# A change to a kernel

A Trainium2 kernel in raw Bass. Each change is traced through the code before it is run; then its result is given, and at the end why.

## The inputs

From the reference program:

~~~python
D_MODEL = 1024
BATCH = 1
SEQ = 512
DEPTH = 2
N_MIXERS = 2
HEAD_DIM_A = 64
DIL_GROUPS = ((128, 1), (512, 4), (2048, 16))
HEADS_PER_GROUP_A = 6
N_HEADS_A = HEADS_PER_GROUP_A * len(DIL_GROUPS)
WIDTH_A = N_HEADS_A * HEAD_DIM_A
N_BUCKETS = 32
T5_MAX_DISTANCE = 1024
N_HEADS_B = 16
QK_NOPE_DIM = 64
QK_ROPE_DIM = 32
V_HEAD_DIM = 64
Q_LORA_RANK = 256
KV_LORA_RANK = 128
WIDTH_B = N_HEADS_B * V_HEAD_DIM
IN_B = Q_LORA_RANK + KV_LORA_RANK + QK_ROPE_DIM + WIDTH_B
ROPE_THETA = 10000.0
Q_BLOCK = 128
DEPTH_A = (DEPTH + N_MIXERS - 1) // N_MIXERS
DEPTH_B = DEPTH // N_MIXERS
DEEPNORM_ALPHA = (2.0 * DEPTH) ** 0.25
DEEPNORM_BETA = (8.0 * DEPTH) ** -0.25
LN_EPS = 1e-5
RMS_EPS = 1e-6
NEG_INF = -1e30
N_META = 16
D_RNN = D_MODEL
LRU_HEADS = 16
LRU_HEAD_DIM = D_RNN // LRU_HEADS
CONV_A = 4
LRU_C = 8.0
D_CONV = D_MODEL
CONV_B = 3
N_GROUPS = 4
EXPERTS_PER_GROUP = 8
N_EXPERTS = N_GROUPS * EXPERTS_PER_GROUP
TOP_K = 2
D_EXPERT = D_MODEL // 2
BLK = 128
def setup_inputs(seed=0):
    out = dict(first_inputs(seed))
    for name, value in second_inputs(seed + 1).items():
        if name != "x":
            out[name + "_2"] = value
    return out
def setup_inputs(seed=0):
    import zlib
    import numpy as np
    out = dict(_drawn_inputs(seed))
    spreads = {}
    factors = {'c': 2.848,
     'rel_bias': 8.0,
     'ada_b': 8.0,
     'a_w_in': 4.845,
     'a_w_out': 6.33,
     'b_w_in': 2.958,
     'b_q_norm': 8.0,
     'b_w_uq': 8.0,
     'b_kv_norm': 8.0,
     'b_w_out': 2.967,
     'lru_conv_b_2': 3.353,
     'lru_b_a_2': 41.419,
     'lru_b_i_2': 21.352,
     'moe_b_group_2': 5.532,
     'moe_b_expert_2': 17.858}
    for name, (base, spread) in spreads.items():
        noise = np.random.default_rng([zlib.crc32(name.encode()), seed]).standard_normal(out[name].shape)
        drawn = base * np.exp(spread * noise) if base else spread * noise
        out[name] = __import__('jax').numpy.asarray(drawn.astype(out[name].dtype))
    for name, factor in factors.items():
        out[name] = (out[name] * factor).astype(out[name].dtype)
    return out
~~~

## The kernel

This version passes the check below. Parts that the changes do not touch are left out, as marked.

~~~python
from collections import deque
from contextlib import ExitStack
import numpy as np
import concourse.bass as bass
from concourse import mybir
F32 = mybir.dt.float32
BF16 = mybir.dt.bfloat16
I32 = mybir.dt.int32
U32 = mybir.dt.uint32
ALU = mybir.AluOpType
ACT = mybir.ActivationFunctionType
AX = mybir.AxisListType
P = 128
D = 1024
DC = D // P
S = 512
# ... lines 17 to 20 left out
HPG = 6
# ... lines 22 to 33 left out
SCALE_B = float(QW) ** -0.5
NE = 32
# ... lines 36 to 39 left out
CAP = 64
HEAVY = 7
FIXED = 2
NBS = NE + HEAVY
NPR = (NBS + 1) // 2
NOVER = 16
NBLK = NBS + NOVER
EMPTY = 1 << 12
# ... lines 48 to 65 left out
        step = dil // 4 if g == 2 else 1
# ... lines 67 to 106 left out
STREAM = plan_slabs()
TURN = {k: n for n, k in enumerate(STREAM)}
def place_slabs():
    slot, use, prev, last, ring_at = [], [], [], {}, 0
# ... lines 111 to 123 left out
        last[s] = n
# ... lines 125 to 150 left out
    after = [[order[i - 1]] if i else [] for i in range(len(order))]
# ... lines 152 to 205 left out
def build(nc, a, out):
    with ExitStack() as ctx:
        def sb(name, shape, dt=F32):
            return ctx.enter_context(nc.sbuf_tensor(name, shape, dt))
        def sem(name):
            return ctx.enter_context(nc.semaphore(name))
# ... lines 212 to 217 left out
        before = sb("before", [P, P], BF16)
# ... lines 219 to 232 left out
        slot_tok = arena[:, 24784:24784 + NBLK].bitcast(I32)
        half_id = arena[:, 24848:24848 + NBLK].bitcast(I32)
        pair_tok = arena[:, 24904:24904 + NPR].bitcast(I32)
        row_cols = arena[:, 24924:24924 + 4 * DC].rearrange("p (l i c) -> p l i c", l=2, i=2)
# ... lines 237 to 242 left out
        ps = ctx.enter_context(nc.psum_tensor("ps", [P, 8, 512], F32))
        def at(o, n):
            return arena[:, o:o + n]
        X = at(0, 5 * D).rearrange("p (t d) -> p t d", d=D)
        HT = at(6144, DC * TM).rearrange("p (c t) -> p c t", t=TM)
        R0 = 10368
        M0 = R0 + 1920
# ... lines 250 to 294 left out
        xeT = [at(M0 + 2048 + 1024 * i, 1024).rearrange("p (c t) -> p c t", t=P) for i in range(2)]
        zg = [at(M0 + 4096 + 256 * i, 256) for i in range(2)]
        hs = [at(M0 + 4608 + 256 * i, 256) for i in range(2)]
        hb = [at(M0 + 5120 + 256 * i, 256).rearrange("p (c h t) -> p h c t", c=2, h=2) for i in range(2)]
        yo = [at(M0 + 5632 + 512 * i, 512) for i in range(2)]
        yin = [at(R0 + 2 * D * i, 2 * D).rearrange("p (k d) -> p k d", k=2) for i in range(5)]
# ... lines 301 to 303 left out
        RT = M0 + 4224
# ... lines 305 to 308 left out
        ohb = at(RT + 800, 80).bitcast(BF16).rearrange("p (t n) -> p t n", n=NE)
# ... lines 310 to 320 left out
        place_i = at(25184 + 3 * NE, 20).bitcast(I32)
        rank = at(25184 + 4 * NE, NE)
        slot_of = at(M0 + 20, 10).rearrange("p (t k) -> p t k", k=2)
        place = at(M0, 10 * 2)
# ... lines 325 to 331 stand in the diff
        assign_no = at(R0 + 15160, 10)
        part_no = at(R0 + 15170, 1)
        ovf = at(RT + 1250, NOVER + 1)
        prow = at(R0, P)
# ... lines 336 to 340 left out
        meta_x = X[:, 4, :]
        squared = at(6144, D)
# ... lines 343 to 346 left out
        x1_d = dram("x1_rows", [S, D])
        h_d = [dram(f"h_rows{l}", [(TM, S)[l], D]) for l in range(2)]
        ya_d = [dram(f"assignment_rows{l}", [2 * (TM, S)[l], D]) for l in range(2)]
# ... lines 350 to 354 left out
        consts_in, numbers_set, hot_ready = sem("consts_in"), sem("numbers_set"), sem("hot_ready")
# ... lines 356 to 360 left out
        vec_own, act_own = sem("vec_own"), sem("act_own")
# ... lines 362 to 371 left out
        lnp_in, row_cols_in = sem("lnp_in"), sem("row_cols_in")
# ... lines 373 to 378 left out
        fac_in, fac_exp = sem("fac_in"), sem("fac_exp")
        s_ready, root_ready = sem("s_ready"), sem("root_ready")
        lam_a, lam_b = sem("lam_a"), sem("lam_b")
        rw_in, h_out = sem("rw_in"), sem("h_out")
# ... lines 383 to 389 stand in the diff
        yo_sent = [sem(f"yo_sent{i}") for i in range(2)]
        yin_in = [sem(f"yin_in{t}") for t in range(5)]
        alpha_done, scale_ready = sem("alpha_done"), sem("scale_ready")
# ... lines 393 to 399 left out
        def bank(name):
            return 2 * (JOB[name] % 2)
        def tokens(tile):
            return slice(0, META) if tile == 4 else slice(META + P * tile, META + P * (tile + 1))
        def rows_of(tile):
            return META if tile == 4 else P
# ... lines 406 to 425 left out
            g, b = LN0 + 8 * (k - 1) + c, LN0 + 40 + 8 * (k - 1) + c
            return cols[:, g:g + 1], cols[:, b:b + 1]
        def turned_whole(k, t):
# ... lines 429 to 434 stand in the diff
            return ps[:, 4 + 2 * (n % 2) + h, :]
        def done(eng, name):
            eng.wait_ge(proj_done, JOB[name] + 1)
# ... lines 438 to 441 left out
        def spread(ap, at_dim, n):
            dims = [list(x) for x in ap.ap]
            return bass.AP(ap.tensor, ap.offset, dims[:at_dim] + [[0, n]] + dims[at_dim:])
# ... lines 445 to 453 left out
        def load_params(eng, which):
            for name, src in which:
                eng.dma_start(prow[PROWS[name]:PROWS[name] + src.shape[0], :], src).then_inc(prow_in, 16)
        block = ctx.enter_context(nc.Block())
        def consumed(turn):
# ... lines 459 to 462 left out
            last = {
# ... lines 464 to 510 left out
        def expert_slab(turn, w):
            return shaped(turn, DC, FE) if w < 2 else shaped(turn, 2, 2 * D)
        def landed(eng, turn):
            eng.wait_ge(slab_landed[SLOT[turn]], 16 * USE[turn])
        def SENT(l, par):
            return 16 * ((NBS * (l + 1) + 1 - par) // 2)
        @block.sync
        def _(sp):
            def dense(turn):
                if PREV[turn] is not None:
                    sp.wait_ge(*consumed(PREV[turn]))
                src = source(*STREAM[turn])
                sp.dma_start(shaped(turn, src.shape[1], src.shape[2]), src).then_inc(slab_landed[SLOT[turn]], 16)
            def experts(l):
                chosen, first = {}, TURN[("expert", l, (0, 0))]
                for _, _, (at_, w) in expert_stream(l):
                    turn = TURN[("expert", l, (at_, w))]
                    if (at_, w) == (FIXED, 0):
                        sp.wait_ge(order_ready, l + 1)
                    if at_ < FIXED:
                        chosen[at_] = at_
                    elif w == 0:
                        chosen[at_] = sp.value_load(order_i[RANK[at_]:RANK[at_] + 1, 0:1], min_val=0, max_val=NE - 1)
                    if PREV[turn] is not None:
                        sp.wait_ge(*consumed(PREV[turn]))
                    if turn == first + RING:
                        sp.wait_ge(*((yT_ready, DC) if l == 0 else (comb_done, COMBINED[(3, 3)] + 1)))
                    if turn == first + RING + 1:
# ... lines 539 to 545 stand in the diff
                        dense(turn)
                o, base = ov[l], first + RING - 1
                sp.wait_ge(y_ready, NBS * (l + 1))
                sp.wait_ge(route_ready, l + 1)
                n_over = sp.value_load(over_i[0:1, NOVER:NOVER + 1], min_val=0, max_val=NOVER)
                with sp.If(n_over > 0):
                    for j in range(NOVER):
                        with sp.If(n_over > j):
                            if j:
                                sp.wait_ge(o["y"], j)
                            e = sp.value_load(over_i[0:1, j:j + 1], min_val=0, max_val=NE - 1)
                            for w in range(3):
                                sp.dma_start(expert_slab(base + w, w), expert_source(l, e, w)).then_inc(o["w"], 16)
                            sp.wait_ge(o["out"], 16 * (j + 1))
                        with sp.Else():
                            sp.nop()
                with sp.Else():
                    sp.nop()
                for par in range(2):
                    sp.wait_ge(yo_sent[par], SENT(l, par))
                for t in ((4, 0, 1, 2, 3), range(NT))[l]:
                    r = rows_of(t)
                    sp.dma_start(yin[t][0:r], ya_d[l][2 * P * t:2 * P * t + 2 * r, :].rearrange("(p k) d -> p k d", k=2))\
                      .then_inc(yin_in[t], 16)
            load_params(sp, PARAMS[:5])
# ... lines 571 to 573 left out
            sp.dma_start(x_first, a["x"][0].rearrange("(t p) d -> p t d", p=P)).then_inc(x_in, 16)
# ... lines 575 to 577 left out
            for t in range(5):
                sp.wait_ge(yin_in[t], 16)
# ... lines 580 to 583 left out
        def _(pe):
            count = [0]
            def begin(name, ahead=0):
                n = count[0] + ahead
                assert JOBS[n] == name, (JOBS[n], name)
                if n >= 2:
                    pe.wait_ge(proj_free[n % 2], n // 2)
                return ps[:, 2 * (n % 2), :], ps[:, 2 * (n % 2) + 1, :]
# ... lines 592 to 598 left out
            def turn_tile(k, t):
                n = TURNED[(k, t)]
                r = rows_of(t)
                src = x_first if k == 0 else X
# ... lines 603 to 905 left out
            def scores_b(u):
                h, t = unit_b(u)
                U = NUA + u
# ... lines 909 to 920 left out
            def pv_b(u, ks):
                h, t = unit_b(u)
                U = NUA + u
# ... lines 924 to 981 left out
            parts_c = [(shaped(turns[k // 4], 4, D), k % 4) for k in range(DC)]
            meta_banks = begin("metaC")
# ... lines 984 to 989 left out
            def meta_out():
                taken(pe, "metaC")
                pe.wait_ge(fold_meta_set, 1)
                b0, b1 = begin("outC_4")
                pe.matmul(b0[0:META, :], fold_meta, meta_parts[:, 0:512], start=True, stop=True).then_inc(half_out, 1)
                end(pe.matmul(b1[0:META, :], fold_meta, meta_parts[:, 512:D], start=True, stop=True))
# ... lines 996 to 1004 left out
            def route(l):
                tiles = range(5 if l == 0 else 4)
                pe.wait_ge(onehot_ready, l + 1)
                b0, _ = begin(f"ranks{l}")
# ... lines 1009 to 1019 stand in the diff
                    r = rows_of(i // 2)
                    pe.wait_ge(hot_ready, (0, 10)[l] + i + 1)
                    ins = pe.matmul(b0[:, 0:NBLK], row_hot[0:r, i, :], block_hot[0:r, i, :], start=False, stop=i == n - 1)
                end(ins)
            def turn_rows(rows, n):
                for c in range(DC):
                    o = P * (c % 4)
                    ins = pe.transpose(ps[:, c // 4, o:o + n], rows[0:n, c:D:DC], ident[0:n, 0:n])
                return ins
            def wide(w, j, rows_t, bank_):
                for k in range(DC):
                    for i in range(2):
                        ins = pe.matmul(ps[CAP * i:CAP * (i + 1), bank_, 256 * j:256 * (j + 1)], rows_t[:, k, :],
                                        w[:, k, 256 * i:256 * (i + 1)], start=k == 0, stop=k == DC - 1)
                return ins
            def turn_hidden(src, bank_):
                for c in range(2):
                    ins = pe.transpose(ps[:, bank_, P * c:P * (c + 1)], src[:, c:256:2], ident[:])
                return ins
            def down(w, hidden, bank_):
                for k in range(FC):
                    for i in range(2):
                        o = D * (k % 2) + 512 * i
                        ins = pe.matmul(ps[CAP * i:CAP * (i + 1), bank_, :], hidden[:, k // 2, k % 2, :], w[:, k // 2, o:o + 512],
                                        start=k == 0, stop=k == FC - 1)
# ... lines 1045 to 1051 stand in the diff
            def block_in(l, n):
                B = NBS * l + n
                tg, tu = (TURN[("expert", l, (BLOCKS[n][0], w))] for w in range(2))
# ... lines 1055 to 1066 stand in the diff
                B = NBS * l + n
                if B >= 2:
                    pe.wait_ge(hb_ready, B - 1)
                pe.wait_ge(hs_ready, B + 1)
                turn_hidden(hs[B % 2], 4 + B % 2).then_inc(tg_ready, 1)
            def block_out(l, n):
                B = NBS * l + n
# ... lines 1074 to 1079 left out
            def over_blocks(l):
# ... lines 1081 to 1083 left out
                with pe.If(n_over > 0):
                    for j in range(NOVER):
                        with pe.If(n_over > j):
                            pe.wait_ge(o["x"], 16 * (j + 1))
                            turn_rows(xe[0], CAP).then_inc(o["xt"], 1)
                            pe.wait_ge(o["xc"], DC * (j + 1))
                            pe.wait_ge(o["w"], 48 * (j + 1))
                            wide(expert_slab(base, 0), 0, xeT[0][:, :, 0:CAP], 2)
                            wide(expert_slab(base + 1, 1), 1, xeT[0][:, :, 0:CAP], 2).then_inc(o["g"], 1)
# ... lines 1093 to 1097 left out
                        with pe.Else():
                            pe.nop()
                with pe.Else():
                    pe.nop()
# ... lines 1102 to 1111 stand in the diff
                    block_turn(l, n)
                    if n % 2 and n + 3 < NBS:
                        turn_pair(l, (n + 3) // 2)
                block_out(l, NBS - 1)
                pe.wait_ge(yo_ready, NBS * (l + 1))
# ... lines 1117 to 1158 left out
        def job_bank(name, n=512):
            return ps[:, bank(name), 0:n]
# ... lines 1161 to 1169 left out
        def _(act):
            own = [0]
            def mark(ins):
                own[0] += 1
                ins.then_inc(act_own, 1)
            def settle():
                act.wait_ge(act_own, own[0])
            def free(ins, name):
                ins.then_inc(proj_free[JOB[name] % 2], 1)
# ... lines 1179 to 1187 left out
            act.activation(csilu[:, 0, :], cols[:, PROWS["c"]:PROWS["c"] + DC], ACT.Tanh, scale=0.5).then_inc(lam_a, 1)
# ... lines 1189 to 1192 left out
            def turn_copy(k, t):
                n = TURNED[(k, t)]
                r = rows_of(t)
                for h in range(2 if turned_whole(k, t) else 1):
                    act.wait_ge(turned, 2 * n + 1 + h)
                    src = turn_bank(n, h)
                    for c in range(4):
                        scale, bias = turn_scales(k, t, 4 * h + c)
# ... lines 1201 to 1263 left out
            def qkv_out(g, i):
# ... lines 1265 to 1268 left out
                if i < 6:
                    dst = (q_g if i < 3 else k_g)[g][:, i % 3, :]
                    src = job_bank(name)
                    if g:
                        dst, src = tiles4(dst), by_residue(src)
# ... lines 1274 to 1276 left out
            def silu_tanh(name, dst, n=512):
                done(act, name)
                act.activation(dst, job_bank(name, n), ACT.Tanh, scale=0.5).then_inc(silu_ready, 1)
            def pt_copy(U, pT):
# ... lines 1281 to 1284 left out
                act.activation(pT[U % 4][:, 0:w], ps[:, (6, 1)[U % 2], 0:w], ACT.Copy).then_inc(pt_copied, 1)
            for i in range(10):
                qkv_out(0, i)
            for u in range(NUA + 1):
                if u < NUA:
                    g, h, n = UNITS_A[u]
                    act.wait_ge(max_ready, u + 1)
                    sp = scores_sb[u % 3]
# ... lines 1293 to 1318 left out
            for c in range(3):
                done(act, f"lat_{c}")
                act.activation(sgB[:, c, :], job_bank(f"lat_{c}"), ACT.Square).then_inc(lat_sq, 1)
# ... lines 1322 to 1359 left out
            for u in range(NUB + 2):
                if u < NUB:
                    U = NUA + u
                    act.wait_ge(max_ready, U + 1)
                    act.wait_ge(pt_ready, U - 2)
                    act.activation(scores_sb[U % 3], ps[:, 4 + U % 2, :], ACT.Exp, bias=nmax[:, 4 + U % 4:5 + U % 4],
                                   scale=SCALE_B, accum_out=dsum[:, U % 4:U % 4 + 1]).then_inc(scores_read, 1)
# ... lines 1367 to 1377 left out
            def lru_decay(c):
                if c >= 2:
                    act.wait_ge(yT_ready, c - 1)
                for name, dst, hbias in ((f"ra_{c}", sT, 0), (f"ri_{c}", gx, 1)):
                    done(act, name)
                    free(act.activation(halves(dst[:, c % 2, :]), job_pair(name, 264), ACT.Tanh, scale=0.5,
                                        bias=half_b[:, hbias, c:c + 1]), name)
                taken(act, f"ra_{c}")
                mark(act.activation(root[:, c % 2, :], sT[:, c % 2, :], ACT.Tanh, scale=lamc[:, 0, c:c + 1], bias=lamc[:, 0, c:c + 1]))
                settle()
                act.activation(sT[:, c % 2, :], sT[:, c % 2, :], ACT.Exp, scale=lamc[:, 1, c:c + 1], bias=lamc[:, 1, c:c + 1])\
                   .then_inc(s_ready, 1)
                act.activation(root[:, c % 2, :], root[:, c % 2, :], ACT.Sqrt, scale=-1.0).then_inc(root_ready, 1)
            for c in range(DC):
# ... lines 1392 to 1396 left out
                act.activation(tB, tB, ACT.Tanh, scale=GELU_C).then_inc(gelu_th, 1)
# ... lines 1398 to 1400 left out
                free(act.activation(halves(upad[:, 3:TM + 3]), job_pair(f"ux_{c}", 264), ACT.Copy), f"ux_{c}")
                if c:
                    lru_decay(c - 1)
            lru_decay(7)
            done(act, "metaC")
            free(act.activation(halves(meta_parts), job_pair("metaC"), ACT.Copy), "metaC")
# ... lines 1407 to 1420 stand in the diff
                act.wait_ge(gu_ready, B + 1)
                if B >= 2:
                    act.wait_ge(hs_ready, B - 1)
                act.activation(zg[B % 2], ps[:, 2 + B % 2, 0:256], ACT.Tanh, scale=0.5).then_inc(tanh_ready, 1)
            def yo_copy(B):
                act.wait_ge(y_ready, B + 1)
                if B >= 2:
# ... lines 1428 to 1437 stand in the diff
                    n = B - NBS * l
                    if n % 2 and n + 3 < NBS:
                        xet_copy(l, (n + 3) // 2)
                yo_copy(NBS * (l + 1) - 1)
# ... lines 1442 to 1444 left out
                with act.If(n_over > 0):
                    for j in range(NOVER):
                        with act.If(n_over > j):
                            act.wait_ge(o["xt"], j + 1)
                            for c in range(DC):
                                act.activation(xeT[0][:, c, 0:CAP], turned_pair(CAP)[:, c, :], ACT.Identity,
                                               scale=row_cols[:, l, 0, c:c + 1], bias=row_cols[:, l, 1, c:c + 1]).then_inc(o["xc"], 1)
                            act.wait_ge(o["g"], j + 1)
                            act.activation(zg[0], ps[:, 2, 0:256], ACT.Tanh, scale=0.5).then_inc(o["t"], 1)
# ... lines 1454 to 1458 left out
                            act.activation(yo[0], ps[:, 6, :], ACT.Copy).then_inc(o["yo"], 1)
# ... lines 1460 to 1463 left out
            def route(l):
                act.wait_ge(pg_in, l + 1)
                nt = 5 if l == 0 else 4
                mark(act.activation(adr[:, 0:nt, 0:NG], adr[:, 0:nt, 0:NG], ACT.Exp))
                act.activation(sm[:, 5, 0:nt], sm[:, 4, 0:nt], ACT.Exp).then_inc(pg_exp, 1)
# ... lines 1469 to 1484 left out
        def _(vec):
            own = [0]
            def mark(ins):
                own[0] += 1
                ins.then_inc(vec_own, 1)
            def settle():
                vec.wait_ge(vec_own, own[0])
            def step(ins):
                mark(ins)
                settle()
            def free(ins, name):
                ins.then_inc(proj_free[JOB[name] % 2], 1)
# ... lines 1497 to 1530 left out
            def turn_copy(k, t):
# ... lines 1532 to 1536 left out
                src = turn_bank(n, 1)
                for c in range(4):
                    scale, bias = turn_scales(k, t, 4 + c)
# ... lines 1540 to 1617 left out
            def mod_copy(i):
                vec.wait_ge(mod_row, i + 1)
                vec.tensor_copy(mod_rows[i], job_bank(f"mod0_{FIRST_MODS[i]}")).then_inc(mod_sum, 1)
# ... lines 1621 to 1647 left out
            def scores_max_a(u):
# ... lines 1649 to 1654 left out
                b, sp = ps[:, 4 + u % 2, :], scores_sb[u % 3]
                if g == 0:
# ... lines 1657 to 1662 left out
                    vec.tensor_reduce(negm[:, 0, n, h:h + 1], sp[:, 0:w], AX.X, ALU.max, negate=True).then_inc(max_ready, 1)
                else:
# ... lines 1665 to 1667 left out
                    vec.tensor_reduce(negm[:, g, :, h], tiles4(sp), AX.X, ALU.max, negate=True).then_inc(max_ready, 1)
            def o_copy_a(pair):
                vec.wait_ge(pv_done, O_LAST[pair] + 1)
                g = pair // 3
                src, dst = ps[:, (7, 3)[pair % 2], :], oT_a[:, pair, :]
                if g:
                    src, dst = tiles4(src), by_residue(dst)
                vec.tensor_copy(dst, src).then_inc(o_copied, 1)
# ... lines 1676 to 1678 left out
            def rows_copy(name):
                g = int(name[-1])
                done(vec, name)
                src, d = job_bank(name)[0:HPG, :], (rows_m if name[0] == "n" else rows_d)[0:HPG, g, :]
                if g:
                    src, d = tiles4(src), by_residue(d)
# ... lines 1685 to 1727 left out
            vec.tensor_tensor(m_, spread(t_, 1, 3), m_, ALU.subtract).then_inc(fac_in, 1)
# ... lines 1729 to 1734 left out
            vec.tensor_tensor(m_, m_, spread(s_, 1, 3), ALU.mult).then_inc(factors_ready, 1)
# ... lines 1736 to 1802 left out
            vec.tensor_reduce(fold4, ident[:].rearrange("p (g m) -> p m g", m=ROPE), AX.X, ALU.add).then_inc(fold4_set, 1)
# ... lines 1804 to 1869 left out
            vec.tensor_reduce(fold_meta, ident[:].rearrange("p (g m) -> p m g", m=32)[:, 0:META, :], AX.X, ALU.add).then_inc(fold_meta_set, 1)
# ... lines 1871 to 1880 left out
            for c in range(DC):
# ... lines 1882 to 1887 left out
                free(vec.scalar_tensor_tensor(halves(yT[:, c, :]), halves(tB), 1.0, job_pair(name, 264), ALU.add, ALU.mult), name)
# ... lines 1889 to 1902 left out
            def route(l):
                nt = 5 if l == 0 else 4
                mark(vec.tensor_tensor(adr[:, 0:nt, 0:NG], lg[:, 0:nt, 0:NG], spread(g8[:, 0:nt, 0], 2, NG), ALU.subtract))
                settle()
                vec.tensor_tensor(sm[:, 4, 0:nt], e8[:, 0:nt, 1], e8[:, 0:nt, 0], ALU.subtract).then_inc(pg_in, 1)
                name = f"ranks{l}"
                done(vec, name)
# ... lines 1910 to 1915 stand in the diff
                settle()
                mark(vec.tensor_tensor(key_col[0:NE], key[0:NE], ident[0:NE, 0:NE], ALU.mult))
                mark(vec.tensor_scalar(need_i, need_i, 6, None, ALU.arith_shift_right))
                settle()
                mark(vec.tensor_reduce(cnt[0:NE, 1, 0:1], key_col[0:NE], AX.X, ALU.add))
# ... lines 1921 to 1924 left out
                free(vec.tensor_copy(rank, job_bank(f"order{l}", NE)), f"order{l}")
                taken(vec, f"order{l}")
                vec.wait_ge(numbers_set, 9)
                mark(vec.tensor_scalar(heavy, rank, float(HEAVY), None, ALU.is_lt))
                mark(vec.scalar_tensor_tensor(base_of, rank, float(HEAVY), rank, ALU.min, ALU.add))
                mark(vec.scalar_tensor_tensor(key[0:NE], rank[0:NE], part_no[0:NE], expert_of[0:NE], ALU.is_equal, ALU.mult))
                settle()
                mark(vec.tensor_tensor(need, need, heavy, ALU.subtract))
                mark(vec.tensor_scalar(full, heavy, float(CAP), float(CAP), ALU.mult, ALU.add))
                mark(vec.tensor_reduce(cnt[0:NE, 0, 0:1], key[0:NE], AX.X, ALU.add))
                mark(vec.scalar_tensor_tensor(over_at, heavy, float(1 - NBS), base_of, ALU.add, ALU.add))
                mark(vec.scalar_tensor_tensor(A, spread(base_of, 1, nt), float(CAP), c, ALU.mult, ALU.add))
# ... lines 1937 to 1940 left out
                free(vec.tensor_tensor(T_, c, spread(full, 1, nt), ALU.is_ge), name)
# ... lines 1942 to 1945 left out
                step(vec.scalar_tensor_tensor(T_, T_, float(CAP), spread(over_at, 1, nt), ALU.mult, ALU.mult))
                step(vec.tensor_tensor(A, A, T_, ALU.add))
                step(vec.tensor_tensor(picked[:, :, 0:nt, :], oh[:, :, 0:nt, :], spread(A, 1, 2), ALU.mult))
                step(vec.tensor_reduce(slot_of[:, 0:nt, :].rearrange("p t k -> p k t"), picked[:, :, 0:nt, :], AX.X, ALU.add))
                slots = slot_of.rearrange("p t k -> p (t k)")
                step(vec.tensor_copy(slot_i[:, 0:2 * nt], slots[:, 0:2 * nt]))
                mark(vec.tensor_scalar(place_i[:, 0:2 * nt], slot_i[:, 0:2 * nt], CAP - 1, None, ALU.bitwise_and))
                mark(vec.tensor_scalar(place_i[:, 10:10 + 2 * nt], slot_i[:, 0:2 * nt], 6, None, ALU.arith_shift_right))
                settle()
                step(vec.tensor_copy(place, place_i))
                for i in range(2 * nt):
                    mark(vec.tensor_scalar(row_hot[:, i, :], column_no, place[:, i:i + 1], None, ALU.is_equal))
                    vec.tensor_scalar(block_hot[:, i, :], block_no, place[:, 10 + i:11 + i], assign_no[:, i:i + 1],
                                      ALU.is_equal, ALU.mult).then_inc(hot_ready, 1)
                vec.wait_ge(pg_exp, l + 1)
                step(vec.tensor_reduce(sm[:, 6, 0:nt], adr[:, 0:nt, 0:NG], AX.X, ALU.add))
                step(vec.scalar_tensor_tensor(sm[:, 7, 0:nt], sm[:, 5, 0:nt], 1.0, sm[:, 6, 0:nt], ALU.add, ALU.mult))
                step(vec.reciprocal(gates[:, 0, 0:nt], sm[:, 7, 0:nt]))
# ... lines 1964 to 1974 stand in the diff
                step(vec.tensor_tensor(ovt, spread(cnt[0:1, 2, :], 1, NOVER), spread(expert_of[0:1, 0:NOVER], 2, NE), ALU.is_le))
                mark(vec.tensor_copy(ovf[0:1, NOVER:NOVER + 1], cnt[0:1, 2, NE - 1:NE]))
                step(vec.tensor_reduce(ovf[0:1, 0:NOVER], ovt, AX.X, ALU.add))
                step(vec.tensor_scalar(ovf[0:1, 0:NOVER], ovf[0:1, 0:NOVER], float(NE - 1), None, ALU.min))
                vec.tensor_copy(over_i[0:1, :], ovf[0:1, :]).then_inc(route_ready, 1)
            def turned_hidden(bank_):
                return ps[:, bank_, 0:256].rearrange("p (c h t) -> p h c t", c=2, h=2)
            def hidden(B):
                vec.wait_ge(tanh_ready, B + 1)
                z, b = zg[B % 2], 2 + B % 2
                vec.scalar_tensor_tensor(z, z, 1.0, ps[:, b, 0:256], ALU.add, ALU.mult).then_inc(zg_ready, 1)
# ... lines 1986 to 1988 left out
                vec.scalar_tensor_tensor(hs[B % 2], z, 0.5, ps[:, b, 256:512], ALU.mult, ALU.mult).then_inc(hs_ready, 1)
            def hidden_copy(B):
                if B >= 2:
                    vec.wait_ge(y_ready, B - 1)
# ... lines 1993 to 2000 stand in the diff
                    if 1 <= n < 5:
                        alpha(l, n - 1)
                    if l == 0 and n == LENT_BACK + 3:
# ... lines 2004 to 2007 left out
                vec.wait_ge(y_ready, NBS * (l + 1))
                with vec.If(n_over > 0):
                    for j in range(NOVER):
                        with vec.If(n_over > j):
                            vec.wait_ge(o["t"], j + 1)
                            vec.scalar_tensor_tensor(zg[0], zg[0], 1.0, ps[:, 2, 0:256], ALU.add, ALU.mult).then_inc(o["z"], 1)
                            vec.wait_ge(o["z"], j + 1)
                            vec.scalar_tensor_tensor(hs[0], zg[0], 0.5, ps[:, 2, 256:512], ALU.mult, ALU.mult).then_inc(o["hs"], 1)
# ... lines 2016 to 2021 left out
            def alpha(l, t):
                r, x = rows_of(t), X[0:rows_of(t), t, :]
                vec.wait_ge(h_out, 16 * (5 if l == 0 else 9))
# ... lines 2025 to 2038 stand in the diff
                x, y = X[0:r, t, :], yin[t][0:r]
                vec.wait_ge(alpha_done, 5 if l == 0 else 9)
                vec.wait_ge(yin_in[t], 16 * (l + 1))
# ... lines 2042 to 2052 left out
            def summed(t):
                o = 32 * (LN[(5, t)] % 2)
                vec.wait_ge(squares_ready, t + 1)
                vec.tensor_scalar(spec[:, o + 14:o + 15], spec[:, o + 2:o + 3], 1.0 / D, LN_EPS, ALU.mult, ALU.add).then_inc(var_ready, 1)
# ... lines 2057 to 2096 left out
        def _(pool):
            own = [0]
            def mark(ins):
                own[0] += 1
                ins.then_inc(pool_own, 1)
# ... lines 2102 to 2136 left out
            def load_lnp(l):
                for i in range(2):
                    v = LNP[l][i]
                    pool.dma_start(lnp[:, i, :], bass.AP(v.tensor, v.offset, [[0, P], [1, D]])).then_inc(lnp_in, 16)
# ... lines 2141 to 2153 left out
            pool.dma_start(X[:, 0:NT, :], a["x"][0].rearrange("(t p) d -> p t d", p=P)).then_inc(x_back, 16)
            pool.wait_ge(factors_ready, 1)
            pool.wait_ge(lnp_in, 32)
            for t in range(NT):
                affine(0, t)
                pool.dma_start(x1_d[P * t:P * (t + 1), :], X[:, t, :]).then_inc(x1_out, 16)
# ... lines 2160 to 2170 left out
            pool.dma_start(X[:, 0:NT, :], x1_d.rearrange("(t p) d -> p t d", p=P)).then_inc(x1_back, 16)
# ... lines 2172 to 2190 left out
            pool.iota(column_no, pattern=[[0, 2], [1, CAP]], base=0, channel_multiplier=0, allow_small_or_imprecise_dtypes=True)\
                .then_inc(numbers_set, 1)
            fives = block_no[:, FIXED:FIXED + 5 * HEAVY].rearrange("p (g j) -> p g j", j=5)
            lights = NE - FIXED - HEAVY
            for at_, pattern, first in ((block_no[:, 0:FIXED], [[1, FIXED]], NBS - FIXED),
# ... lines 2196 to 2199 left out
                pool.iota(at_, pattern=pattern, base=first, channel_multiplier=0, allow_small_or_imprecise_dtypes=True)\
                    .then_inc(numbers_set, 1)
            pool.iota(assign_no, pattern=[[2 * P, 5], [1, 2]], base=-EMPTY, channel_multiplier=2, allow_small_or_imprecise_dtypes=True)\
                .then_inc(numbers_set, 1)
            pool.memset(empty_row, float(EMPTY)).then_inc(numbers_set, 1)
            pool.iota(part_no, pattern=[[0, 1]], base=0, channel_multiplier=1, allow_small_or_imprecise_dtypes=True)\
                .then_inc(numbers_set, 1)
            for l in range(2):
                for i, v in enumerate((a["ln_g_2"][l, 0], a["ln_b_2"][l, 0])):
                    pool.dma_start(row_cols[:, l, i, :], v.rearrange("(p c) -> p c", c=DC)).then_inc(row_cols_in, 16)
# ... lines 2210 to 2214 left out
            def rows_out(l, t):
                r0 = P * t
                pool.wait_ge(normed, 2 * LN[(2 + 2 * l, t)] + 2)
                pool.dma_start(h_d[l][r0:r0 + rows_of(t), :], X[0:rows_of(t), t, :]).then_inc(h_out, 16)
# ... lines 2219 to 2226 left out
            def gather(l, j):
                J, n = NPR * l + j, pair_rows(j)
                if J >= 2:
                    pool.wait_ge(xt_done, J - 1)
                gather_rows(l, pair_tok[0:n, j:j + 1], xe[J % 2][0:n]).then_inc(xe_landed[J % 2], 16)
            def scatter(l, n):
                B = NBS * l + n
                pool.wait_ge(yo_ready, B + 1)
                scatter_rows(l, n, yo[B % 2]).then_inc(yo_sent[B % 2], 16)
# ... lines 2236 to 2243 stand in the diff
                for n in range(NBS):
                    scatter(l, n)
                    if n % 2 and (n + 7) // 2 < NPR:
                        gather(l, (n + 7) // 2)
                    if l == 0 and n == LENT_BACK:
                        pool.wait_ge(*consumed(max(t for t in range(len(STREAM)) if SLOT[t] == LENT and STREAM[t][1] == 0)))
                        pool.dma_start(X[0:META, 4, :], h_d[0][S:TM, :]).then_inc(meta_back, 16)
                    if l == 1 and n == NBS - 2:
# ... lines 2252 to 2258 left out
                with pool.If(n_over > 0):
                    for j in range(NOVER):
                        with pool.If(n_over > j):
                            gather_rows(l, slot_tok[0:CAP, NBS + j:NBS + j + 1], xe[0][0:CAP]).then_inc(o["x"], 16)
                            pool.wait_ge(o["yo"], j + 1)
                            scatter_rows(l, NBS + j, yo[0]).then_inc(o["out"], 16)
# ... lines 2265 to 2316 left out
~~~

## The check

Each version is built for the chip and then run in the instruction-level simulator with its race detector on. The run must end, and the outputs must be finite and agree with the reference within bounds. A version can fail by a data race, a semaphore race, a deadlock, NaN or inf, wrong values, a read of memory that it has not written, or a refusal by the build. The simulator fills memory that was never written with NaN and refuses most reads of bytes that still belong to an earlier tile.

## Change 1, to the kernel above

~~~diff
--- before.py
+++ after.py
@@ -325,7 +325,9 @@
         picked = at(M0 + 32, 2 * 5 * NE).rearrange("p (k t n) -> p k t n", k=2, n=NE)
         emptied = at(M0 + 6400, NBLK)
         row_hot = at(M0 + 576, 10 * P).rearrange("p (i r) -> p i r", r=P)
-        block_hot = at(M0 + 1856, 10 * NBLK).rearrange("p (i b) -> p i b", b=NBLK)
+        chosen_rows = at(6144, 10 * CAP).rearrange("p (i j) -> p i j", j=CAP)
+        chosen_at = at(M0 + 352, 10).rearrange("p (t e) -> p t e", e=FIXED)
+        block_hot = at(M0 + 3072, 10 * NBLK).rearrange("p (i b) -> p i b", b=NBLK)
         ovt = at(M0 + 5632, NOVER * NE)[0:1].rearrange("p (j e) -> p j e", e=NE)
         column_no = at(R0 + 14976, P)
         block_no = at(R0 + 15104, NBLK)
@@ -383,7 +385,8 @@
         pg_in, pg_exp, onehot_ready, tok_ready = (sem(n) for n in ("pg_in", "pg_exp", "onehot_ready", "tok_ready"))
         order_ready, above_ready = sem("order_ready"), sem("above_ready")
         xe_landed = [sem(f"xe_landed{i}") for i in range(2)]
-        xt_done, xet_copied, xet_half = sem("xt_done"), sem("xet_copied"), sem("xet_half")
+        xt_done, xet_copied = sem("xt_done"), sem("xet_copied")
+        chosen_ready, chunk_chosen = sem("chosen_ready"), sem("chunk_chosen")
         gu_ready, tanh_ready, hs_ready, tg_ready, hb_ready, y_ready, yo_ready = (
             sem(n) for n in ("gu_ready", "tanh_ready", "hs_ready", "tg_ready", "hb_ready", "y_ready", "yo_ready"))
         zg_ready, gate_done = sem("zg_ready"), sem("gate_done")
@@ -429,6 +432,10 @@
             return k == 4 and t != 3
         def pair_rows(j):
             return P if 2 * j + 1 < NBS else CAP
+        def gathered(J):
+            return J // 2 + 1 - (J // NPR + 1) * (J % 2 == 0)
+        def chosen_pair(c):
+            return ps[:, 6 + c // 4, P * (c % 4):P * (c % 4 + 1)]
         def turned_pair(n):
             return ps[:, 0:2, :].rearrange("p b (c t) -> p (b c) t", t=P)[:, :, 0:n]
         def turn_bank(n, h):
@@ -539,7 +546,7 @@
                         done(sp, f"router{l}_3")
                     if turn == first + RING + 2:
                         sp.wait_ge(h_out, 16 * (5 if l == 0 else 9))
-                        sp.wait_ge(xe_landed[NPR * l % 2], 16 * (NPR * l // 2 + 1))
+                        sp.wait_ge(xt_done, NPR * l + 1)
                     sp.dma_start(expert_slab(turn, w), expert_source(l, chosen[at_], w)).then_inc(slab_landed[SLOT[turn]], 16)
                 if l == 0:
                     for turn in range(first + 3 * NE, first + 3 * NE + 2):
@@ -1009,11 +1016,22 @@
                 for t in tiles:
                     product(b0[:, NE * t:NE * (t + 1)], [(before[:], ohb[:, t, :])] + [(ones_h[:], ohb[:, s, :]) for s in range(t)])
                 end(product(b0[:, 160:192], [(ones_h[:], ohb[:, s, :]) for s in tiles]))
+                def chosen(c):
+                    for t in tiles:
+                        r = rows_of(t)
+                        ins = pe.matmul(chosen_pair(c), X[0:r, t, c:D:DC], chosen_rows[0:r, FIXED * t:FIXED * (t + 1), :],
+                                        start=t == 0, stop=t == tiles[-1])
+                    ins.then_inc(chunk_chosen if c < DC - 1 else xt_done, 1)
+                pe.wait_ge(chosen_ready, l + 1)
+                chosen(0)
                 pe.wait_ge(above_ready, l + 1)
                 b0, _ = begin(f"order{l}")
                 end(product(b0[:, 0:NE], [(ones_h[0:NE, :], above[0:NE, :])]))
-                b0, _ = begin(f"table{l}")
-                n = 2 * len(tiles)
+                for c in range(1, DC):
+                    chosen(c)
+            def table(l):
+                _, b0 = begin(f"table{l}")
+                n = 2 * (5 if l == 0 else 4)
                 pe.wait_ge(numbers_set, 9)
                 pe.matmul(b0[:, 0:NBLK], ones[0:1, :], empty_row, start=True, stop=False)
                 for i in range(n):
@@ -1045,7 +1063,7 @@
                 return ins
             def turn_pair(l, j):
                 J = NPR * l + j
-                pe.wait_ge(xe_landed[J % 2], 16 * (J // 2 + 1))
+                pe.wait_ge(xe_landed[J % 2], 16 * gathered(J))
                 if J:
                     pe.wait_ge(xet_copied, J)
                 turn_rows(xe[J % 2], pair_rows(j)).then_inc(xt_done, 1)
@@ -1055,12 +1073,12 @@
                 J = NPR * l + n // 2
                 rows_t = xeT[J % 2][:, :, CAP * (n % 2):CAP * (n % 2 + 1)]
                 pe.wait_ge(xet_copied, J + 1)
-                if n == 0:
-                    pe.wait_ge(xet_half, l + 1)
                 if B >= 2:
                     pe.wait_ge(hs_ready, B - 1)
                 landed(pe, tg)
                 wide(expert_slab(tg, 0), 0, rows_t, 2 + B % 2).then_inc(gate_done, 1)
+                if n == 0:
+                    table(l)
                 landed(pe, tu)
                 wide(expert_slab(tu, 1), 1, rows_t, 2 + B % 2).then_inc(gu_ready, 1)
             def block_turn(l, n):
@@ -1102,10 +1120,9 @@
             def experts(l):
                 pe.wait_ge(proj_free[0], (count[0] + 1) // 2)
                 pe.wait_ge(proj_free[1], count[0] // 2)
-                turn_pair(l, 0)
                 for n in range(NBS):
                     block_in(l, n)
-                    if n == 0:
+                    if n == 1:
                         turn_pair(l, 1)
                     if n:
                         block_out(l, n - 1)
@@ -1407,14 +1424,17 @@
             normed_and_turned(3, 2, ORDER_C, lag=1)
             def xet_copy(l, j):
                 J, n = NPR * l + j, pair_rows(j)
-                act.wait_ge(xt_done, J + 1)
+                if j:
+                    act.wait_ge(xt_done, J + 1)
                 if J >= 2:
                     act.wait_ge(gu_ready, NBS * l + max(0, 2 * j - 2))
-                last = DC // 2 if j == 0 else DC
-                for c in range(last):
-                    ins = act.activation(xeT[J % 2][:, c, 0:n], turned_pair(n)[:, c, :], ACT.Identity, scale=row_cols[:, l, 0, c:c + 1],
+                for c in range(DC):
+                    if j == 0:
+                        act.wait_ge(*((chunk_chosen, (DC - 1) * l + c + 1) if c < DC - 1 else (xt_done, J + 1)))
+                    src = turned_pair(n)[:, c, :] if j else chosen_pair(c)
+                    ins = act.activation(xeT[J % 2][:, c, 0:n], src, ACT.Identity, scale=row_cols[:, l, 0, c:c + 1],
                                          bias=row_cols[:, l, 1, c:c + 1])
-                    if c < last - 1:
+                    if c < DC - 1:
                         mark(ins)
                 ins.then_inc(xet_copied, 1)
             def gate_tanh(B):
@@ -1428,10 +1448,11 @@
                     act.wait_ge(yo_sent[B % 2], 16 * (B // 2))
                 act.activation(yo[B % 2], ps[:, 6 + B % 2, :], ACT.Copy).then_inc(yo_ready, 1)
             def experts(l):
+                act.wait_ge(row_cols_in, 64)
                 xet_copy(l, 0)
                 for B in range(NBS * l, NBS * (l + 1)):
                     gate_tanh(B)
-                    if B == NBS * l:
+                    if B == NBS * l + 1:
                         xet_copy(l, 1)
                     if B > NBS * l:
                         yo_copy(B - 1)
@@ -1910,6 +1931,11 @@
                 b = job_bank(name)
                 c = b[:, 0:NE * nt].rearrange("p (t n) -> p t n", n=NE)
                 load = b[:, 160:192]
+                vec.wait_ge(numbers_set, 9)
+                step(vec.scalar_tensor_tensor(chosen_at[:, 0:nt, :], ohb[:, 0:nt, 0:FIXED], -float(EMPTY), c[:, :, 0:FIXED], ALU.mult, ALU.add))
+                vec.scalar_tensor_tensor(chosen_rows[:, 0:FIXED * nt, :], spread(column_no[:, 0:CAP], 1, FIXED * nt), -float(EMPTY),
+                                         spread(chosen_at[:, 0:nt, :].rearrange("p t e -> p (t e)"), 2, CAP), ALU.add, ALU.is_equal)\
+                   .then_inc(chosen_ready, 1)
                 A, T_ = elm[:, 0:nt, :], tq[:, 0:nt, :]
                 mark(vec.scalar_tensor_tensor(key, load, 64.0, key_bias[:], ALU.mult, ALU.add))
                 mark(vec.tensor_scalar(need_i, load, float(CAP - 1), None, ALU.add))
@@ -1964,11 +1990,12 @@
                 mark(vec.tensor_tensor(gates[:, 1, 0:nt], gates[:, 0, 0:nt], sm[:, 5, 0:nt], ALU.mult))
                 name = f"table{l}"
                 done(vec, name)
-                step(vec.tensor_copy(slot_tok, job_bank(name, NBLK)))
+                by_slot = ps[:, bank(name) + 1, 0:NBLK]
+                step(vec.tensor_copy(slot_tok, by_slot))
                 lo, hi = slice(0, CAP), slice(CAP, P)
                 vec.tensor_scalar(pair_tok[lo], slot_tok[lo, 0:NBS:2], 1, None, ALU.arith_shift_right).then_inc(tok_ready, 1)
                 vec.tensor_scalar(pair_tok[hi, 0:NBS // 2], slot_tok[hi, 1:NBS:2], 1, None, ALU.arith_shift_right).then_inc(tok_ready, 1)
-                free(vec.tensor_copy(emptied, job_bank(name, NBLK)), name)
+                free(vec.tensor_copy(emptied, by_slot), name)
                 taken(vec, name)
                 vec.tensor_scalar(half_id, emptied, 2.0, upper[:, 0:1], ALU.mult, ALU.add).then_inc(tok_ready, 1)
                 vec.tensor_scalar(slot_tok[lo, NBS:NBLK], slot_tok[lo, NBS:NBLK], 1, None, ALU.arith_shift_right).then_inc(tok_ready, 1)
@@ -1993,8 +2020,6 @@
                 vec.wait_ge(tg_ready, B + 1)
                 vec.tensor_copy(hb[B % 2], turned_hidden(4 + B % 2)).then_inc(hb_ready, 1)
             def experts(l):
-                vec.wait_ge(row_cols_in, 64)
-                first_rows(l)
                 for n in range(NBS):
                     hidden(NBS * l + n)
                     hidden_copy(NBS * l + n)
@@ -2025,14 +2050,6 @@
                 vec.wait_ge(lnp_in, 32 * (3 + 2 * l))
                 step(vec.scalar_tensor_tensor(x, x, ALPHA, lnp[0:r, 0, :], ALU.mult, ALU.mult))
                 vec.scalar_tensor_tensor(x, lnp[0:r, 1, :], ALPHA, x, ALU.mult, ALU.add).then_inc(alpha_done, 1)
-            def first_rows(l):
-                vec.wait_ge(xt_done, NPR * l + 1)
-                for c in range(DC // 2, DC):
-                    ins = vec.tensor_scalar(xeT[NPR * l % 2][:, c, :], turned_pair(P)[:, c, :], row_cols[:, l, 0, c:c + 1],
-                                            row_cols[:, l, 1, c:c + 1], ALU.mult, ALU.add)
-                    if c < DC - 1:
-                        mark(ins)
-                ins.then_inc(xet_half, 1)
             def combine(l, t, between=None):
                 n = COMBINED[(3 + 2 * l, t)]
                 r = rows_of(t)
@@ -2236,8 +2253,7 @@
             def experts(l):
                 pool.wait_ge(h_out, 16 * (5 if l == 0 else 9))
                 pool.wait_ge(tok_ready, 4 * l + 2)
-                for j in range(2):
-                    gather(l, j)
+                gather(l, 1)
                 pool.wait_ge(tok_ready, 4 * l + 4)
                 gather(l, 2)
                 gather(l, 3)
~~~

### Trace

**1. Hunks in order.**
- Layout: new `chosen_rows` (words 6144..6784), new `chosen_at` (M0+352, 10 words); `block_hot` moves from M0+1856 to M0+3072.
- Semaphores: `xet_half` goes; `chosen_ready`, `chunk_chosen` come.
- Helpers `gathered(J)` and `chosen_pair(c)` (PSUM banks 6, 7).
- SP waits on `xt_done` in place of `xe_landed`.
- PE `route`: `chosen(c)` matmuls; the table product becomes `table(l)` on the job's second bank.
- `turn_pair` waits `16 * gathered(J)`.
- `block_in` drops `xet_half`, calls `table(l)` at n == 0.
- PE `experts`: no `turn_pair(l, 0)`; pair 1 turns at n == 1.
- ACT `xet_copy`: pair 0 read from `chosen_pair`, all 8 chunks; ACT waits `row_cols_in`; pair 1 copied one block later.
- Vector builds `chosen_at`, `chosen_rows`; reads the table at `bank(name) + 1`; `first_rows` goes.
- Pool drops `gather(l, 0)`.

**2. Constants.** NBS = 39, NPR = 20, NBLK = 55, R0 = 10368, M0 = 12288.

**3. Does `gathered` count the gathers?** J=1 gives 1, J=2 gives 1, J=18 gives 9, J=19 gives 10, J=21 gives 11, J=22 gives 12 − 2 = 10, J=39 gives 20. Even gathers are J = 2..18 (nine), then 22 as the tenth; odd ones are untouched. All agree.

`xt_done` still rises 20 times a layer, `chosen(7)` standing in for pair 0. `chunk_chosen` rises 7 times, matching `(DC - 1) * l + c + 1`.

**4. Shapes and values.** The stationary operand is `X[0:r, t, c:D:DC]`, [r, 128]; the moving one is [r, 2, 64]; the output is 128 columns. `chosen_at` is rank − 4096 where the token picks expert e, and the plain rank otherwise. `column_no − 4096` lies in −4096..−4033, so only picked tokens of rank below 64 match. The first instruction has one PSUM input and the second has none. Groups in a bank run one after another; the Trainium skill, "PSUM — Partial Sum Buffer", says a later `first_mm` clears bits and leaves data, so finished chunks survive. For t = 4 only META rows are read.

**5. Who reads bank 6 while PE writes it?** `chosen_pair(c)` puts c = 0..3 in bank 6 (columns 0, 128, 256, 384) and c = 4..7 in bank 7, on all 128 partitions. PE issues `chosen(0)`, waits on `above_ready`, runs the order job, then runs `for c in range(1, DC): chosen(c)` with no wait inside. ACT at j == 0, c = 0 waits `chunk_chosen >= 1`, then reads `ps[:, 6, 0:128]`. Nothing holds `chosen(1)` (bank 6, columns 128:256) until that read ends, and nothing holds the read until `chosen(3)` ends. ACT's `mark` raises only `act_own`, which PE does not wait on in these lines.

At c = 1 ACT waits `chunk_chosen >= 2` and reads columns 128:256 while PE writes `chosen(2)` at 256:384. At c = 4..6 the same holds in bank 7. Only c = 3 and c = 7 are clear.

Can ACT be held elsewhere until PE is done? Its printed waits before the copy are `pg_in` in `route` and `row_cols_in`; `pg_in` rises before the vector even waits for `ranks`. The `J >= 2` wait on `gu_ready` at l = 1 is 39, already met. The same PSUM page states that a TensorE write and a ScalarE read on one bank and quadrant collide even at disjoint columns, with wrong data or dropped writes. The removed code waited for `xt_done` after the whole transpose. These accesses are ordered by bytes and unordered by bank: a bank conflict.

**6. `block_hot` against `xeT`.** `block_hot` now spans M0+3072..M0+3622. `xeT[0]` is M0+2048..3072 and `xeT[1]` is M0+3072..4096. Pair 0 has J = 0 and J = 20, both `xeT[0]`, so it misses `block_hot`. `xeT[1]` is first written by `xet_copy(l, 1)` after `xt_done >= J + 1`, raised by `turn_pair(l, 1)`, a transpose issued after `table(l)`; matmuls complete in program order by the PSUM page. `yin[3]` starts at R0+6144 = M0+4224, and `yin[2]` covers M0+2176..4224, as the old place did in part. The overlap closes on `xt_done`.

**7. `row_hot` against the gathers.** `row_hot` is M0+576..1856 and is read by `table(l)`. Gathers wait `tok_ready`, which follows `done(vec, name)` for the table. `chosen_at` at M0+352..362 starts where `picked` (32 + 320) ends and stops short of 576; the `step` orders its write before its read.

**8. The table's bank.** `bank(name) + 1` is 1 or 3. If 3, `block_in(l, 1)` writes bank `2 + B % 2`. For l = 0, B = 1, that is bank 3, with waits `xet_copied >= 1` and `landed` only; the vector reads `by_slot` after `done`, and `B >= 2` is false. For l = 1, B = 39 at n = 0 itself writes bank 3 before the table, and B = 40 writes bank 2. So l = 0 needs bank 1. For l = 1 bank 3 would overwrite gate columns 0:55, so it needs bank 1 too. With bank 1, `turn_pair(l, 1)` writes banks 0 and 1 after `xe_landed[1]`, which follows `tok_ready >= 4l + 2`. That orders `step(vec.tensor_copy(slot_tok, by_slot))`, but `free(vec.tensor_copy(emptied, by_slot), name)` comes after those two increments, and `turn_pair` does not wait on `proj_free`. The wait at the head of `experts` now runs before the table job is counted, where it used to cover it. That is a second unordered pair on bank 1. The job parity is set in lines left out.

**9. `chosen_rows` over HT.** It sits at 6144, inside `HT`. The vector writes it after `ranks` is done, which follows `onehot_ready` and the router matmuls on PE. SP's slab at `first + RING + 2` waits `xt_done >= 20l + 1`, after the last read of X by `chosen(7)`. The address of the slab behind `done(sp, router)` is left out.

**10. Deadlock?** PE: `chosen` → `xet_copied` 1 → `wide` → `table` (needs `hot_ready`, from the vector after the order job) → up product → `gu_ready`. The vector waits on the table before `hidden(0)`, and PE needs `hs_ready` only in `block_turn(0)`, after the table. `turn_pair(l, 1)` at n = 1 needs the gather, whose `tok_ready` is raised by then. ACT runs `gate_tanh(1)`, `xet_copy(1)`, `yo_copy(0)`; PE turns pair 1 before `block_out(0)`. At n = 1, `turn_pair(l, 2)` waits `xet_copied >= 2`, raised by that copy. `yo_copy` on bank 6 follows the copies on ACT's queue, and `down` follows `xet_copied`. No cycle forms.

**11. Weighing.** Counts, shapes and values close, and no cycle appears. First met is step 5: ACT reading banks 6 and 7 chunk by chunk while PE writes further chunks there, unordered on every schedule in layer 0. Step 8's `emptied` read against `turn_pair(l, 1)` comes later and rests partly on unseen parity. The forecast is a data race on PSUM.

Verdict before the run: it fails with a data race (chance of passing: 36 in 100).

### Result

The version failed with a data race.

~~~text
PsumBankConflict: PSUM bank conflict (core 0): Activation READ(ps) and the earlier PE WRITE(ps) both use PSUM bank 6, partitions 0-31, and nothing orders them: the earlier instruction is PE instruction #2243 and engine Activation is only synchronized with PE instructions through #2233.
Prior Instruction I-5300 :  PE Matmult out=[dt.float32@ps_set+3328:[[4096, 128], [1, 128]]] in=[dt.float32@arena_set+6528:[[25600, 128], [1, 128]], dt.float32@arena_set+3074:[[25600, 128], [8, 128]]] start_tensor_calc=False stop_tensor_calc=False tile_size=(128, 128) tile_position=(0, 0) 
Current Instruction I-13556 : ACT Activation wait:S[chunk_chosen]>=1 out=[dt.float32@arena_set+14336:[[25600, 128], [1, 128]]] in=[dt.float32@ps_set+3072:[[4096, 128], [1, 128]], dt.float32@arena_set+24932:[[25600, 128], [1, 1]], dt.float32@arena_set+24924:[[25600, 128], [1, 1]], 0] func=ActivationFunctionType.Identity  update:S[act_own]++1
~~~

## Trying a fix

Step 5 found it: Activation's wait `chunk_chosen>=1` synchronizes through PE #2233, while #2243 writes `chosen(2)` at ps+3328, bank 6, beside the read at ps+3072. A repair must finish each bank's four chunks before reading that bank; one wait at c = 0 and another at c = 4 do so.

~~~diff
--- before.py
+++ after.py
@@ -1430,6 +1430,6 @@
                     act.wait_ge(gu_ready, NBS * l + max(0, 2 * j - 2))
                 for c in range(DC):
-                    if j == 0:
-                        act.wait_ge(*((chunk_chosen, (DC - 1) * l + c + 1) if c < DC - 1 else (xt_done, J + 1)))
+                    if j == 0 and c % 4 == 0:
+                        act.wait_ge(*((chunk_chosen, (DC - 1) * l + 4) if c == 0 else (xt_done, J + 1)))
                     src = turned_pair(n)[:, c, :] if j else chosen_pair(c)
                     ins = act.activation(xeT[J % 2][:, c, 0:n], src, ACT.Identity, scale=row_cols[:, l, 0, c:c + 1],
~~~

`chunk_chosen` at 7l + 4 puts bank 6 reads after `chosen(3)`, and `xt_done` does the same for bank 7; PE needs nothing from this copy before `chosen(7)`, so no cycle forms. Before `turn_pair(l, 1)`, `block_turn(l, 0)` waits `hs_ready`, which closes step 8's `emptied` worry. A hidden risk remains: `gu_ready` no longer follows the gather, so `zg[0]`, which overlaps words from RT, may meet routing reads at addresses left out. Chance of passing: 66 in 100.

The patched version passed the check.

The run confirms that both waits order the bank reads and that no deadlock or wrong value follows; the patched version was not run on a chip. The patch cures the fault. It gives up copying chunks 0 to 2 before `chosen(3)` and 4 to 6 before `chosen(7)`; bank 6 can still be copied during bank 7's products. "each bank's four chunks" holds for this mapping only, and "must" is too strong: PE could instead wait for each copy before its next product in the same bank. The `zg[0]` risk guessed at left-out addresses; the run reported none.

## Why change 1 failed

The rule is in the Trainium skill, "PSUM — Partial Sum Buffer": two engines on one bank and quadrant must be ordered, whatever the columns. On a chip an overlap raises a collision error and the reader mostly gets wrong data.

In `xet_copy` and `first_rows` the passing kernel read `turned_pair` only after `xt_done`, raised by the last transpose.

The trace in hindsight. Step 5 decided it. Its phrase "Only c = 3 and c = 7 are clear" is true: c = 0, 1, 2, 4, 5, 6 all conflict. The step only leaves c = 2 unnamed, which waits `chunk_chosen >= 3` and reads bank 6 while `chosen(3)` writes it. Its "dropped writes" does not fit this pair: the page reports them for ScalarE and VectorE writes, and here ScalarE only reads.

Step 8 rested on job parity left out, step 9 on a slab address left out. Step 8's "second unordered pair on bank 1" is false. At n = 0 PE runs `block_turn(l, 0)`, whose `pe.wait_ge(hs_ready, B + 1)` stands before `block_in(l, 1)` and `turn_pair(l, 1)`. The vector raises `hs_ready` in `hidden`, after `route` and its `emptied` copy, as step 10 itself has it; the lines that call `route` and `experts` on the vector engine are left out. The same wait would order a table read in bank 3 before `block_in(0, 1)`, so "l = 0 needs bank 1" does not follow either. These lines are unchanged in the patched version.

To carry over. When a per-chunk semaphore lets ScalarE or VectorE start copying matmul results early, map each chunk to its PSUM bank and check that every TensorE write into that bank and quadrant is ordered before or after the copy, not only the write of the chunk's own columns.
